# A change to a kernel

A Trainium2 kernel in Tile. Each change is traced through the code before it is run; then its result is given, and at the end why.

## The inputs

From the reference program:

~~~python
D_MODEL = 1024
BATCH = 1
SEQ = 256
DEPTH = 2
MIX_A = D_MODEL // 2
RET_HEADS = 4
RET_HEAD_DIM = (D_MODEL - MIX_A) // RET_HEADS
RET_WIDTH = RET_HEADS * RET_HEAD_DIM
IN_COLS = 2 * MIX_A + 4 * RET_WIDTH
CONV_WIDTH = 31
RET_CHUNK = 128
ROPE_BASE = 10000.0
S5_GROUP = 16
S5_GROUPS = D_MODEL // S5_GROUP
S5_STATE = 64
D_FF = 4 * D_MODEL
N_EVEN = (DEPTH + 1) // 2
N_ODD = DEPTH // 2
EPS = 1e-6
DEPTH_2 = 1
MEM_LEN = 256
GLA_HEADS = 4
GLA_DK = 64
GLA_DV = 128
GLA_RANK = 16
GLA_TAU = 16.0
GLA_CHUNK = 64
GLA_QK = GLA_HEADS * GLA_DK
GLA_V = GLA_HEADS * GLA_DV
FOX_HEADS = 4
FOX_HD = 128
FOX_W = FOX_HEADS * FOX_HD
FOX_BLOCK = 128
MEM_HEADS = 4
MEM_HD = 128
MEM_W = MEM_HEADS * MEM_HD
N_BRANCH = 3
BRANCH_W = 512
D_FF_2 = -(-8 * D_MODEL // (3 * 256)) * 256
IN_SIZES = (GLA_QK, GLA_QK, GLA_V, GLA_V, GLA_RANK,
            FOX_W, FOX_W, FOX_W, FOX_HEADS,
            MEM_W,
            N_BRANCH * D_MODEL)
IN_WIDTH = sum(IN_SIZES)
def setup_inputs(seed=0):
    out = dict(first_inputs(seed))
    for name, value in second_inputs(seed + 1).items():
        if name != "x":
            out[name + "_2"] = value
    return out
def setup_inputs(seed=0):
    import zlib
    import numpy as np
    out = dict(_drawn_inputs(seed))
    spreads = {}
    factors = {'conv_b': 8.0,
     'cln_g': 5.587,
     'cln_b': 8.0,
     's5_lam_re': 64.0,
     'g_mix_2': 3.464,
     'b_gla_a_2': 3.838,
     'g_gla_out_2': 8.0,
     'b_fox_f_2': 5.384,
     'g_fox_q_2': 8.0,
     'g_fox_k_2': 23.315,
     'g_mem_2': 8.0,
     'g_mem_q_2': 8.0,
     'g_mem_k_2': 8.0,
     'b_gate_2': 2.913,
     'g_ffn_2': 11.907}
    for name, (base, spread) in spreads.items():
        noise = np.random.default_rng([zlib.crc32(name.encode()), seed]).standard_normal(out[name].shape)
        drawn = base * np.exp(spread * noise) if base else spread * noise
        out[name] = jnp.asarray(drawn.astype(out[name].dtype))
    for name, factor in factors.items():
        out[name] = (out[name] * factor).astype(out[name].dtype)
    return out
~~~

## The kernel

This version passes the check below. Parts that the changes do not touch are left out, as marked.

~~~python
import math
from contextlib import ExitStack, contextmanager
import numpy as np
import concourse.bass as bass
from concourse import mybir
F32 = mybir.dt.float32
F32R = mybir.dt.float32r
U8 = mybir.dt.uint8
I32 = mybir.dt.int32
AF = mybir.ActivationFunctionType
ALU = mybir.AluOpType
MT = bass.MemoryType
T = 256
# ... lines 14 to 30 left out
    fox = np.zeros((128, 1), np.float32)
# ... lines 32 to 64 left out
    bc = []
# ... lines 66 to 74 left out
def constants():
# ... lines 76 to 84 left out
    G = np.exp(lg[:, None, None] * dist) * 128 ** -0.5
    G = G.reshape(4, 2, 128, T).transpose(2, 0, 1, 3).reshape(128, 2048)
    ident = np.eye(128)
# ... lines 88 to 92 left out
    const = np.concatenate([ident, cosT, sinT, G, scan, causal, sel.reshape(128, 512)], 1).astype(np.float32)
    s, c = np.arange(128)[:, None], np.arange(128)[None, :]
# ... lines 95 to 104 stand in the diff
    def sb(self, shape, dt=F32, tag=None):
# ... lines 106 to 113 stand in the diff
        w = self.wr.tile([128, 2048], F32, name=self.name("w"), tag="w")[:, :kn * n].rearrange("p (k n) -> p k n", n=n)
        self.nc.sync.dma_start(w, src)
        return w
    def split(self, w, kn, n):
        hi = self.wh.tile([128, 2048], F32R, name=self.name("hi"), tag="hi")[:, :kn * n].rearrange("p (k n) -> p k n", n=n)
        lo = self.wh.tile([128, 2048], F32R, name=self.name("lo"), tag="lo")[:, :kn * n].rearrange("p (k n) -> p k n", n=n)
        self.nc.scalar.activation(hi, w, AF.Copy)
        self.nc.vector.tensor_tensor(lo, w, hi.bitcast(F32), op=ALU.subtract)
        return hi, lo
    def piece(self, name, j, k0=0, kn=8, n=256):
        src = self.I[name][j][:, k0:k0 + kn, :]
        return self.split(self.load(src, kn, n), kn, n)
    def hilo(self, hi, lo, h):
        self.nc.scalar.activation(hi, h, AF.Copy)
        self.nc.vector.tensor_tensor(lo, h, hi.bitcast(F32), op=ALU.subtract)
    def mm3(self, ps, sh, sl, mh, ml, start, stop):
        mm = self.nc.tensor.matmul
        mm(ps, sh, mh, start=start, stop=False, skip_group_check=True)
        mm(ps, sh, ml, start=False, stop=False, skip_group_check=True)
        mm(ps, sl, mh, start=False, stop=stop, skip_group_check=True)
    def lin(self, ps, W, act, ks, start=True, stop=True, cols=(0, 1)):
        for n, (k, ka) in enumerate(ks):
            for ci, c in enumerate(cols):
                s = slice(c * 128, c * 128 + 128)
                self.mm3(ps[:, ci], W[0][:, k, s], W[1][:, k, s], act[0][:, ka], act[1][:, ka],
                         start and n == 0 and ci == 0, stop and n == len(ks) - 1 and ci == len(cols) - 1)
    def lin_tok(self, ps, W, act):
        for k in range(8):
            for c in range(2):
                s = slice(c * 128, c * 128 + 128)
                self.mm3(ps[:, c], act[0][:, k, s], act[1][:, k, s], W[0][:, k], W[1][:, k],
                         k == 0 and c == 0, k == 7 and c == 1)
    def rsqrt(self, r, ms):
        nc = self.nc
        shape = list(r.shape)
# ... lines 149 to 155 left out
    def rms(self, x):
        nc = self.nc
        acc = None
        for i in range(4):
            sq = self.sb([128, 2, T])
            nc.scalar.activation(sq, x[:, 2 * i:2 * i + 2], AF.Square)
            if acc is not None:
                nc.vector.tensor_tensor(sq, sq, acc, op=ALU.add)
            acc = sq
        ps = self.ps()
        for c in range(2):
            nc.tensor.matmul(ps[:, :T], self.inv1024, acc[:, c], start=c == 0, stop=c == 1)
        r = self.sb([128, T])
        self.rsqrt(r, ps[:, :T])
        return r
    def col(self, name, i=0, n=1):
        a = VEC[name][0] + i
        return self.vec[:, a:a + n]
    def normed(self, x, r, g, shift=None):
        nc = self.nc
        hh, hl = self.sb([128, 8, T], F32R, "h"), self.sb([128, 8, T], F32R, "h")
        for c in range(8):
            h = self.sb([128, T])
            nc.vector.scalar_tensor_tensor(h, x[:, c], g[:, c:c + 1], r, op0=ALU.mult, op1=ALU.mult)
            if shift is None:
                self.hilo(hh[:, c], hl[:, c], h)
            else:
                nc.scalar.activation(hh[:, c], h, AF.Identity, bias=shift[:, c:c + 1])
                nc.vector.scalar_tensor_tensor(hl[:, c], h, shift[:, c:c + 1], hh[:, c].bitcast(F32), op0=ALU.add, op1=ALU.subtract)
        return hh, hl
    def dump(self, name, ap):
        if name in self.dbg:
            self.nc.sync.dma_start(self.dbg[name], ap)
    def setup(self):
# ... lines 190 to 192 left out
        self.ident = self.keep([128, 128], "ident")
# ... lines 194 to 207 left out
        self.crep = self.keep([128, 8, 32], "crep")
        nc.vector.tensor_scalar_mul(self.crep, a[:, :, None].to_broadcast([128, 8, 32]), 0.5)
# ... lines 210 to 216 stand in the diff
            for q in range(4):
                nc.tensor.matmul(ps[32 * q:32 * q + 32], self.crep[:, k], w[:, 512 * q:512 * q + 512], start=k == 0, stop=k == 7,
                                 tile_position=(0, 32 * q))
            yield
        t = self.sb([128, 512])
        nc.vector.transpose(t, ps)
        nc.vector.tensor_tensor(self.mod[l][:, 16 * grp:16 * grp + 16], t.rearrange("p (c i) -> p c i", i=32)[:, :, 0],
                                self.col("ada_b", 48 * l + 16 * grp, 16), op=ALU.add)
        yield
    def modv(self, l, which):
        return self.mod[l][:, 8 * which:8 * which + 8]
    def modg(self, l, which, norm):
        g = self.keep([128, 8], self.name("modg"))
        self.nc.vector.scalar_tensor_tensor(g, self.modv(l, which), 1.0, self.col("norm_g", 16 * l + 8 * norm, 8),
                                            op0=ALU.add, op1=ALU.mult)
        return g
    def residual(self, x, j, ps, gate):
        for c in range(2):
            n = 2 * j + c
            self.nc.vector.scalar_tensor_tensor(x[:, n], ps[:, c], gate[:, n:n + 1], x[:, n], op0=ALU.mult, op1=ALU.add)
    @contextmanager
    def phase(self, **bufs):
        old = dict(self.pools)
        with ExitStack() as es:
            for t, b in bufs.items():
# ... lines 242 to 251 stand in the diff
        nc.gpsimd.memset(apad[:, :, 271:288], 0.0)
        cw = self.sb([128, 124])
# ... lines 254 to 261 stand in the diff
        acc = self.sb([128, 4, T])
# ... lines 263 to 266 left out
        def conv(n):
            for _ in range(n):
                if not taps:
                    return
                tau, ch = taps.pop(0)
                w = cw[:, 31 * ch + tau:31 * ch + tau + 1]
                src = apad[:, ch, tau:tau + T]
                if tau == 0:
# ... lines 275 to 290 stand in the diff
                nc.vector.tensor_tensor(t1, ps, bc(cst[:, 0], slice(0, 128)), op=ALU.mult)
                nc.vector.tensor_tensor(t2[lo], ps[hi], bc(cst[:, 1], hi), op=ALU.mult)
                nc.vector.tensor_tensor(t2[hi], ps[lo], bc(cst[:, 1], lo), op=ALU.mult)
                nc.vector.tensor_tensor(dst[:, 2 * j:2 * j + 2], t1, t2, op=ALU.add)
                conv(16)
            qk.append(dst)
        q, k = qk
# ... lines 298 to 327 stand in the diff
            nc.vector.tensor_tensor(r, r, po, op=ALU.mult)
            nc.vector.tensor_tensor(r, r, gs, op=ALU.mult)
# ... lines 330 to 335 stand in the diff
        xc = acc
        nc.vector.tensor_tensor(xc, acc, mu[:, None, :].to_broadcast([128, 4, T]), op=ALU.subtract)
        var = self.ps()[:, :T]
        for ch in range(4):
# ... lines 340 to 347 left out
        for ch in range(4):
            z, t = self.sb([128, T]), self.sb([128, T])
            nc.vector.tensor_tensor(z, xc[:, ch], r, op=ALU.mult)
            nc.vector.tensor_scalar(z, z, cg[:, ch:ch + 1], cg[:, 4 + ch:5 + ch], op0=ALU.mult, op1=ALU.add)
            nc.scalar.activation(t, z, AF.Tanh)
            nc.vector.scalar_tensor_tensor(t, t, 1.0, z, op0=ALU.add, op1=ALU.mult)
# ... lines 354 to 365 stand in the diff
            hid[q] = hh, hl
            for j in range(4):
                ps = self.pair()
                self.lin(ps, self.piece(f"fc1_{l}", 4 * q + j), h, K8)
                r = self.sb([128, 2, T])
# ... lines 371 to 383 stand in the diff
                fc1(q + 1)
            fc2(q)
    def tiny(self, shape=(128, 64), dt=F32):
        self.nt = getattr(self, "nt", 0) + 1
        return self.prep.tile(list(shape), dt, name=f"tiny{self.nt}")
    def cmul(self, eng, o, a, b, t):
        tt = eng.tensor_tensor
        tt(t[0], a[0], b[0], op=ALU.mult)
        tt(t[1], a[1], b[1], op=ALU.mult)
        tt(o[0], t[0], t[1], op=ALU.subtract)
        tt(t[0], a[0], b[1], op=ALU.mult)
        tt(t[1], a[1], b[0], op=ALU.mult)
        tt(o[1], t[0], t[1], op=ALU.add)
    def exp_exact(self, out, z):
# ... lines 398 to 407 left out
        for k in (720, 120, 24, 6, 2, 1):
# ... lines 409 to 429 stand in the diff
        v.tensor_tensor(z, lr, dt, op=ALU.mult)
        self.exp_exact(mag, z)
        yield
# ... lines 433 to 437 left out
        c2 = float(np.float32(2 * math.pi - c1))
# ... lines 439 to 464 stand in the diff
        v.reciprocal(den, den)
        v.tensor_tensor(n, nr, lr, op=ALU.mult)
        v.tensor_tensor(a, ni, li, op=ALU.mult)
        v.tensor_tensor(n, n, a, op=ALU.add)
        v.tensor_tensor(f[0], n, den, op=ALU.mult)
        v.tensor_tensor(n, ni, lr, op=ALU.mult)
# ... lines 471 to 537 stand in the diff
            Bb = [work([128, 4, 16], f"Bb{k}") for k in range(2)]
            Bx = [work([128, 4, 4, 16], f"Bx{k}") for k in range(2)]
            tb = [work([128, 4, 16], f"tb{k}") for k in range(2)]
            self.cmul(nc.gpsimd, Bb, B, [f[k][:, g, None].to_broadcast([128, 4, 16]) for k in range(2)], tb)
            for k in range(2):
# ... lines 543 to 551 stand in the diff
                    nc.tensor.matmul(o[:, 0:128], Bx[k][:, e, 0:2].rearrange("p d c -> p (d c)"), Vf[:, e, k], start=k == 0, stop=k == 1,
# ... lines 553 to 556 left out
            if i % 8 == 0:
                Ks = work([128, 8, 144], "Ks")
            nc.scalar.copy(Ks[:, i % 8], pk[:, 0:144])
            if i % 8 == 7:
                Kd = self.Kd[i // 8].rearrange("(i e) c l -> e c i l", e=4)
                for e in range(4):
                    r0 = 32 * e
                    nc.sync.dma_start(Kd[e, :, :, 128:240], Ks[r0:r0 + 16, :, 0:112])
# ... lines 565 to 583 stand in the diff
            for s4 in range(2):
# ... lines 585 to 588 left out
                src = ps.rearrange("p (s i c) -> p s i c", s=4, i=8)
                if s4:
                    v.tensor_copy(o, src)
# ... lines 592 to 597 stand in the diff
                nc.tensor.transpose(ps[:, 128 * i:128 * i + 128], H2[:, 4 * i4 + i].rearrange("p s c -> p (s c)"), self.ident)
            o = U[:, 4 * i4:4 * i4 + 4].rearrange("p i x -> p (i x)")
            o2 = Ur[:, 4 * i4:4 * i4 + 4].rearrange("p i e j -> p (i e) j")[:, :, ::-1]
# ... lines 601 to 618 stand in the diff
            for s in range(8):
                nc.sync.dma_start(Mt[16 * s:16 * s + 16].rearrange("c i e n -> c (i e) n"),
# ... lines 621 to 675 left out
            if ip % 4 == 3:
                ih = ip // 4
                for t2 in range(2):
                    po = self.ps().rearrange("p (t e j) -> p t e j", t=4, e=4)
                    for t in range(4):
# ... lines 681 to 704 stand in the diff
            h = self.sb([128, T])
            self.nc.vector.scalar_tensor_tensor(h, x[:, c], g[:, c:c + 1], r, op0=ALU.mult, op1=ALU.mult)
            self.nc.scalar.activation(u[:, c % 2, :, c // 2], h.rearrange("p (j s) -> p s j", s=8), AF.Identity, bias=shift[:, c:c + 1])
        return u
# ... lines 709 to 719 left out
            nc.vector.scalar_tensor_tensor(dst[:, 2 * n:2 * n + 2], ps, g, r, op0=ALU.mult, op1=ALU.mult)
# ... lines 721 to 727 stand in the diff
        return r
# ... lines 729 to 735 left out
    def softmax_out(self, po, L, v, hd, qb, nk):
# ... lines 737 to 742 left out
        pt = self.ps()[:, :128 * nk]
# ... lines 744 to 746 left out
        nc.scalar.copy(p, pt)
        for b in range(nk):
# ... lines 749 to 755 stand in the diff
        self.heads(mk, "w_mkv", (0, 1), h, self.col("g_mem_k"))
        self.tok(mv, "w_mkv", (2, 3), h)
        return mk, mv
    def block2(self, x, h, mk, mv):
        nc, v = self.nc, self.nc.vector
        tt = v.tensor_tensor
        K8 = [(k, k) for k in range(8)]
# ... lines 763 to 780 left out
        ps = self.ps()[:, :T]
        W = self.piece("w_small", 0, n=128)
# ... lines 783 to 792 left out
        for b in range(2):
            nc.tensor.transpose(pc[:, 4 * b:4 * b + 4], cum[:, 128 * b:128 * b + 128], self.ident[0:4, 0:4])
        cq = self.sb([128, 2, 4])
# ... lines 796 to 802 stand in the diff
            nc.scalar.activation(la[:, c], pa[:, c], AF.Identity, bias=self.col("b_gla_a", c))
# ... lines 804 to 809 left out
# ... lines 810 to 815 stand in the diff
        v.scalar_tensor_tensor(qi, ps, 0.125, ep, op0=ALU.mult, op1=ALU.mult)
        ps = self.pair()
        self.lin(ps, self.piece("w_in2", 1), h, K8)
        tt(ki, ps, en, op=ALU.mult)
        tt(ko, ps, eo, op=ALU.mult)
# ... lines 821 to 838 left out
        nc.scalar.copy(kt, pT)
        S = self.sb([128, 2, 3, T])
# ... lines 841 to 847 stand in the diff
                    d, e = slice(64 * a, 64 * a + 64), slice(128 * a, 128 * a + 128)
# ... lines 849 to 853 left out
        for c in range(2):
            pg = self.pair()
            self.lin(pg, self.piece("w_in2", 4 + c), h, K8)
            t, gs = self.sb([128, 2, T]), self.sb([128, 2, T])
# ... lines 858 to 864 stand in the diff
                for b in range(2):
                    nc.tensor.matmul(po[:, a, 128 * b:128 * b + 128], gv[:, b, vs], P[:, a, c, b], start=a == 0 and b == 0, stop=False, skip_group_check=True)
                for n in range(1, 4):
                    ts = slice(64 * n, 64 * n + 64)
                    nc.tensor.matmul(po[:, a, ts], S[:, c, n - 1, 128 * a:128 * a + 128], qi[:, c, ts], start=False,
                                     stop=a == 1 and n == 3, skip_group_check=True)
            r = self.headnorm(po)
            for a in range(2):
# ... lines 873 to 884 stand in the diff
# ... lines 885 to 889 left out
                    v.scalar_tensor_tensor(L, pl, cq[:, qb, hd:hd + 1], causal[:, T - nk:], op0=ALU.add, op1=ALU.add)
                    self.softmax_out(po[:, a, 128 * qb:128 * qb + 128], L, fv, hd, qb, qb + 1)
# ... lines 892 to 901 stand in the diff
                    pl = self.ps()[:, :T]
                    nc.tensor.matmul(pl, mq[:, hd, 128 * qb:128 * qb + 128], mk[:, hd], start=True, stop=True)
                    L = self.sb([128, T])
                    nc.scalar.copy(L, pl)
                    self.softmax_out(po[:, a, 128 * qb:128 * qb + 128], L, mv, hd, qb, 2)
# ... lines 907 to 912 stand in the diff
                ps = self.pair()
                self.lin(ps, self.piece("w_in2", 14 + 4 * i + j), h, K8)
# ... lines 915 to 920 stand in the diff
                W = self.piece("w_br", i * 2 + j, kn=4, n=512)
# ... lines 922 to 930 left out
        for j in range(4):
            ps = self.pair()
            self.lin(ps, self.piece("w_out2", j), (mh, ml), K8)
            v.scalar_tensor_tensor(x[:, 2 * j:2 * j + 2], ps, 0.5, x[:, 2 * j:2 * j + 2], op0=ALU.mult, op1=ALU.add)
# ... lines 935 to 941 stand in the diff
            j0, nj = parts[q]
# ... lines 943 to 949 stand in the diff
                nc.scalar.activation(t, pg, AF.Tanh, scale=0.5)
                v.scalar_tensor_tensor(t, t, 1.0, pg, op0=ALU.add, op1=ALU.mult)
# ... lines 952 to 966 left out
    def build(self, stop=None):
        nc = self.nc
        with ExitStack() as es:
# ... lines 970 to 1010 stand in the diff
                for c in range(8):
# ... lines 1012 to 1022 stand in the diff
# ... lines 1023 to 1026 left out
    I = {n[3:-5]: nc.dram_tensor(n, a.shape, mybir.dt.from_np(a.dtype), kind="ExternalInput").ap() for n, a in arrays.items()}
# ... lines 1028 to 1033 left out
~~~

## The check

Each version is built for the chip and then run in the instruction-level simulator with its race detector on. The run must end, and the outputs must be finite and agree with the reference within bounds. A version can fail by a data race, a semaphore race, a deadlock, NaN or inf, wrong values, a read of memory that it has not written, or a refusal by the build. The simulator fills memory that was never written with NaN and refuses most reads of bytes that still belong to an earlier tile. Tile gives a tile its slot at its first write; tiles of one tag take their slots in the order in which the code first writes them, while other ready work may be reordered; a deadlock over slots is found when the kernel is built.

## Change 1, to the kernel above

~~~diff
--- before.py
+++ after.py
@@ -95,10 +95,23 @@
     gm = ((s // 64 == c // 64) & (s <= c)).astype(np.float32)
     return {"const": np.ascontiguousarray(const), "gmask": gm}
 C_ID, C_COS, C_SIN, C_G, C_SCAN, C_CAUSAL, C_SEL = 0, 128, 384, 640, 2688, 2944, 3200
+class Fill:
+    def __init__(self, *gens):
+        self.gens = list(gens)
+    def step(self, n=1):
+        while n and self.gens:
+            try:
+                next(self.gens[0])
+                n -= 1
+            except StopIteration:
+                self.gens.pop(0)
+    def drain(self):
+        self.step(1 << 30)
 class K:
     def __init__(self, tc, I, out, dbg):
         self.tc, self.nc, self.I, self.out, self.dbg = tc, tc.nc, I, out, dbg or {}
         self.n = 0
+        self.mark = lambda label: None
     def name(self, p):
         self.n += 1
         return f"{p}{self.n}"
@@ -106,8 +119,8 @@
         n = int(np.prod(shape[1:])) * (1 if dt == U8 else 4)
         tag = tag or ("s8" if n > 4096 else "s4" if n > 2048 else "s2" if n > 1024 else "s1" if n > 256 else "s0")
         return self.pools[tag].tile(shape, dt, name=self.name(tag), tag=tag)
-    def ps(self, shape=(128, 512)):
-        return self.psum.tile(list(shape), F32, name=self.name("ps"), tag="ps")
+    def ps(self, tag="at"):
+        return self.psum[tag].tile([128, 512], F32, name=self.name(tag), tag=tag)
     def keep(self, shape, name, dt=F32):
         return self.cpool.tile(shape, dt, name=name)
     def load(self, src, kn, n):
@@ -210,7 +223,7 @@
         self.mod = [self.keep([128, 48], f"mod{l}") for l in range(2)]
     def ada(self, l, grp):
         nc = self.nc
-        ps = self.ps()
+        ps = self.ps("f")
         for k in range(8):
             w = self.wr.tile([128, 2048], F32, name=self.name("w"), tag="w")
             nc.sync.dma_start(w, self.I["ada"][l, grp, k])
@@ -242,10 +255,14 @@
                 self.pools[t] = es.enter_context(self.tc.tile_pool(name=self.name("phase"), bufs=b))
             yield
         self.pools = old
-    def pair(self):
-        return self.ps().rearrange("p (c t) -> p c t", c=2)
+    def pair(self, tag="mm"):
+        return self.ps(tag).rearrange("p (c t) -> p c t", c=2)
     def mixer0(self, x, h, fill):
         nc = self.nc
+        piece = self.piece
+        def step_piece(*a):
+            fill.step(self.rate)
+            return piece(*a)
         K8 = [(k, k) for k in range(8)]
         apad = self.sb([128, 4, 288])
         nc.gpsimd.memset(apad[:, :, 0:15], 0.0)
@@ -254,8 +271,8 @@
         nc.vector.tensor_scalar_mul(cw, self.col("conv_w", 0, 124), 0.5)
         for j in range(2):
             pv, pg = self.pair(), self.pair()
-            self.lin(pv, self.piece("w_in", j), h, K8)
-            self.lin(pg, self.piece("w_in", 2 + j), h, K8)
+            self.lin(pv, step_piece("w_in", j), h, K8)
+            self.lin(pg, step_piece("w_in", 2 + j), h, K8)
             t = self.sb([128, 2, T])
             nc.scalar.activation(t, pg, AF.Tanh, scale=0.5)
             nc.vector.scalar_tensor_tensor(apad[:, 2 * j:2 * j + 2, 15:271], t, 1.0, pv, op0=ALU.add, op1=ALU.mult)
@@ -275,16 +292,15 @@
                     nc.vector.tensor_scalar(acc[:, ch], src, w, self.col("conv_b", ch), op0=ALU.mult, op1=ALU.add)
                 else:
                     nc.vector.scalar_tensor_tensor(acc[:, ch], src, w, acc[:, ch], op0=ALU.mult, op1=ALU.add)
+        self.mark("m0.ret")
         cst = self.sb([128, 2, T])
         nc.sync.dma_start(cst, self.I["const"][:, C_COS:C_COS + 512].rearrange("p (a t) -> p a t", a=2))
-        G = self.sb([128, 4, 2, T])
-        nc.sync.dma_start(G, self.I["const"][:, C_G:C_G + 2048].rearrange("p (h m t) -> p h m t", h=4, m=2))
         qk = []
         for s in range(2):
             dst = self.sb([128, 4, T])
             for j in range(2):
                 ps = self.pair()
-                self.lin(ps, self.piece("w_in", 4 + 2 * s + j), h, K8)
+                self.lin(ps, step_piece("w_in", 4 + 2 * s + j), h, K8)
                 t1, t2 = self.sb([128, 2, T]), self.sb([128, 2, T])
                 bc = lambda a, p: a[p][:, None, :].to_broadcast([len(range(*p.indices(128))), 2, T])
                 lo, hi = slice(0, 64), slice(64, 128)
@@ -298,30 +314,32 @@
         v = self.sb([128, 2, 512])
         for j in range(2):
             ps = self.pair()
-            self.lin_tok(ps, self.piece("w_in", 8 + j), h)
+            self.lin_tok(ps, step_piece("w_in", 8 + j), h)
             nc.scalar.copy(v[:, :, 256 * j:256 * j + 256], ps)
             conv(16)
         ch_, cl_ = self.sb([128, 8, T], F32R), self.sb([128, 8, T], F32R)
         for j in range(2):
+            G = self.sb([128, 2, 2, T])
+            nc.sync.dma_start(G, self.I["const"][:, C_G + 1024 * j:C_G + 1024 * j + 1024].rearrange("p (h m t) -> p h m t", h=2, m=2))
             pg = self.pair()
-            self.lin(pg, self.piece("w_in", 10 + j), h, K8)
+            self.lin(pg, step_piece("w_in", 10 + j), h, K8)
             t, gs = self.sb([128, 2, T]), self.sb([128, 2, T])
             nc.scalar.activation(t, pg, AF.Tanh, scale=0.5)
             nc.scalar.mul(gs, pg, 0.5)
             nc.vector.scalar_tensor_tensor(gs, t, 1.0, gs, op0=ALU.add, op1=ALU.mult)
-            po = self.pair()
+            po = self.pair("at")
             for c in range(2):
                 hd = 2 * j + c
-                pS = self.pair()
+                pS = self.pair("at")
                 for m in range(2):
                     nc.tensor.matmul(pS[:, m], k[:, hd, 128 * m:128 * m + 128], q[:, hd], start=True, stop=True)
                 p = self.sb([128, 2, T])
-                nc.vector.tensor_tensor(p, pS, G[:, hd], op=ALU.mult)
+                nc.vector.tensor_tensor(p, pS, G[:, c], op=ALU.mult)
                 for m in range(2):
                     nc.tensor.matmul(po[:, c], v[:, m, 128 * hd:128 * hd + 128], p[:, m], start=m == 0, stop=m == 1)
             sq = self.sb([128, 2, T])
             nc.scalar.activation(sq, po, AF.Square)
-            pm = self.pair()
+            pm = self.pair("at")
             nc.tensor.matmul(pm, self.inv128, sq, start=True, stop=True)
             r = self.sb([128, 2, T])
             self.rsqrt(r, pm)
@@ -330,6 +348,7 @@
             self.hilo(ch_[:, 4 + 2 * j:6 + 2 * j], cl_[:, 4 + 2 * j:6 + 2 * j], r)
             conv(16)
         conv(1000)
+        self.mark("m0.ln")
         mu = self.ps()[:, :T]
         for ch in range(4):
             nc.tensor.matmul(mu, self.inv512, acc[:, ch], start=ch == 0, stop=ch == 3)
@@ -354,12 +373,12 @@
             self.hilo(ch_[:, ch], cl_[:, ch], t)
         for j in range(4):
             ps = self.pair()
-            self.lin(ps, self.piece("w_out", j), (ch_, cl_), [(k, k) for k in (4, 5, 6, 7, 0, 1, 2, 3)])
+            self.lin(ps, step_piece("w_out", j), (ch_, cl_), [(k, k) for k in (4, 5, 6, 7, 0, 1, 2, 3)])
             self.residual(x, j, ps, self.modv(0, 2))
     def ffn(self, x, h, l, fill):
         nc = self.nc
         K8 = [(k, k) for k in range(8)]
-        acc = [self.pair() for _ in range(4)]
+        acc = [self.pair("at") for _ in range(4)]
         hid = {}
         def fc1(q):
             hh, hl = self.sb([128, 8, T], F32R), self.sb([128, 8, T], F32R)
@@ -371,13 +390,13 @@
                 nc.scalar.activation(r, ps, AF.Relu)
                 nc.vector.tensor_tensor(r, r, r, op=ALU.mult)
                 self.hilo(hh[:, 2 * j:2 * j + 2], hl[:, 2 * j:2 * j + 2], r)
-                next(fill, None)
+                fill.step(self.rate)
         def fc2(q):
             for j in range(4):
                 self.lin(acc[j], self.piece(f"fc2_{l}", j, 8 * q), hid[q], K8, start=q == 0, stop=q == 3)
                 if q == 3:
                     self.residual(x, j, acc[j], self.modv(l, 5))
-                next(fill, None)
+                fill.step(self.rate)
         fc1(0)
         for q in range(4):
             if q < 3:
@@ -409,21 +428,31 @@
             v.scalar_tensor_tensor(p, p, 1.0 / k, r, op0=ALU.add, op1=ALU.mult)
         v.tensor_scalar(sc, n, 8388608.0, 1065353216.0, op0=ALU.mult, op1=ALU.add)
         v.scalar_tensor_tensor(out, p, 1.0, sc.bitcast(F32), op0=ALU.add, op1=ALU.mult)
-    def s5_prep(self, eng):
+    def powers(self, PW, u, n, t):
+        nc, v = self.nc, self.nc.vector
+        nc.gpsimd.memset(PW[0][:, 0], 1.0)
+        nc.gpsimd.memset(PW[1][:, 0], 0.0)
+        for k in range(2):
+            nc.scalar.copy(PW[k][:, 1], u[k])
+        m = 1
+        while m < n:
+            bc = [PW[k][:, m:m + 1].to_broadcast([128, m, 64]) for k in range(2)]
+            self.cmul(v, [PW[k][:, m + 1:2 * m + 1] for k in range(2)], [PW[k][:, 1:m + 1] for k in range(2)], bc, [t[k][:, :m] for k in range(2)])
+            m *= 2
+    def s5_prep(self, ev, ew):
         nc, I, v = self.nc, self.I, self.nc.vector
         dram = lambda shape, n: self.dram.tile(list(shape), F32, name=n)
         self.Wd = [dram([128, 4, 256], f"Wd{i}") for i in range(16)]
         self.Vd = [dram([128, 4, 256], f"Vd{i}") for i in range(16)]
         self.Kd = [dram([32, 16, 240], f"Kd{i}") for i in range(2)]
-        self.Ed = dram([128, 2, 64, 32], "Ed")
-        Qd = dram([2, 8, 64, 128], "Qd")
+        self.Ed = [dram([128, 2, 16, 32], f"Ed{i}") for i in range(4)]
+        work = lambda shape, tag: self.prep.tile(shape, F32, name=self.name(tag), tag=tag)
         lr, li, ls = self.tiny(), self.tiny(), self.tiny()
         nc.sync.dma_start(lr, I["lam_re"])
         nc.sync.dma_start(li, I["lam_im"])
         for d in range(2):
             src = I["lstep"][d]
             nc.sync.dma_start(ls[64 * d:64 * d + 64], bass.AP(tensor=src.tensor, offset=src.offset, ap=[[0, 64], [1, 64]]))
-        work = lambda shape, tag: self.prep.tile(shape, F32, name=self.name(tag), tag=tag)
         v.tensor_scalar_min(lr, lr, -1e-4)
         dt, mag, z, th, n, a = (self.tiny() for _ in range(6))
         self.exp_exact(dt, ls)
@@ -439,26 +468,21 @@
         for cc in (c1, c2, 2 * math.pi - c1 - c2):
             v.scalar_tensor_tensor(th, n, -cc, th, op0=ALU.mult, op1=ALU.add)
         v.tensor_scalar(th, th, -3.1415925, 3.1415925, op0=ALU.max, op1=ALU.min)
-        u = [self.tiny(), self.tiny()]
+        u, ab = [self.tiny(), self.tiny()], [self.tiny(), self.tiny()]
         hp = self.tiny([128, 1])
         v.memset(hp, math.pi / 2)
         nc.scalar.activation(u[1], th, AF.Sin)
         nc.scalar.activation(a, th, AF.Abs)
         nc.scalar.activation(u[0], a, AF.Sin, scale=-1.0, bias=hp[:, 0:1])
-        PW = [self.tiny([128, 9, 64]) for _ in range(2)]
-        t = [work([128, 8, 64], "tv0"), work([128, 8, 64], "tv1")]
-        nc.gpsimd.memset(PW[0][:, 0], 1.0)
-        nc.gpsimd.memset(PW[1][:, 0], 0.0)
         for k in range(2):
-            v.tensor_tensor(PW[k][:, 1], mag, u[k], op=ALU.mult)
-        for m in (1, 2, 4):
-            bc = [PW[k][:, m:m + 1].to_broadcast([128, m, 64]) for k in range(2)]
-            self.cmul(v, [PW[k][:, m + 1:2 * m + 1] for k in range(2)], [PW[k][:, 1:m + 1] for k in range(2)], bc, [t[k][:, :m] for k in range(2)])
+            v.tensor_tensor(ab[k], mag, u[k], op=ALU.mult)
+        PW = [work([128, 9, 64], w) for w in ("V", "W")]
+        t = [work([128, 8, 64], "tw0"), work([128, 8, 64], "tw1")]
+        self.powers(PW, ab, 8, t)
         yield
-        den, f = self.tiny(), [self.tiny(), self.tiny()]
-        nr = self.tiny()
-        v.tensor_scalar_sub(nr, PW[0][:, 1], 1.0)
-        ni = PW[1][:, 1]
+        den, f, nr = self.tiny(), [self.tiny(), self.tiny()], self.tiny()
+        v.tensor_scalar_sub(nr, ab[0], 1.0)
+        ni = ab[1]
         v.tensor_tensor(den, lr, lr, op=ALU.mult)
         v.tensor_tensor(n, li, li, op=ALU.mult)
         v.tensor_tensor(den, den, n, op=ALU.add)
@@ -471,67 +495,51 @@
         v.tensor_tensor(a, nr, li, op=ALU.mult)
         v.tensor_tensor(n, n, a, op=ALU.subtract)
         v.tensor_tensor(f[1], n, den, op=ALU.mult)
-        q0 = [work([128, 8, 64], f"qw{k}") for k in range(2)]
+        q0 = [work([128, 8, 64], f"tv{k}") for k in range(2)]
         bc = [f[k][:, None, :].to_broadcast([128, 8, 64]) for k in range(2)]
         self.cmul(v, q0, [PW[k][:, 0:8] for k in range(2)], bc, t)
+        Q, PV = ([self.tiny([128, 8, 64]) for _ in range(2)] for _ in range(2))
         for k in range(2):
-            q = work([128, 8, 64], "bw0")
-            nc.scalar.copy(q[64:128], q0[k][64:128])
-            nc.scalar.copy(q[0:64], q0[k][0:64, ::-1])
-            ps = self.ps()
-            for b in range(4):
-                nc.tensor.transpose(ps[:, 128 * b:128 * b + 128], q[:, 2 * b:2 * b + 2].rearrange("p s g -> p (s g)"), self.ident)
-            qs = work([128, 4, 128], "bw1")
-            nc.scalar.copy(qs.rearrange("p b x -> p (b x)"), ps)
-            nc.sync.dma_start(Qd[k].rearrange("(b s) g x -> (s g) b x", s=2), qs)
-        yield
-        PV = [self.tiny([128, 8, 64]) for _ in range(2)]
-        for k in range(2):
+            nc.scalar.copy(Q[k][0:64], q0[k][0:64, ::-1])
+            nc.scalar.copy(Q[k][64:128], q0[k][64:128])
             nc.scalar.copy(PV[k][0:64], PW[k][0:64, 1:9])
             nc.scalar.copy(PV[k][64:128], PW[k][64:128, 8:0:-1])
         yield
-        ph = []
-        for m in range(8):
-            if m >= 3:
-                ph.append(u)
+        for m in range(3):
             w = [self.tiny(), self.tiny()]
             self.cmul(v, w, u, u, [den, nr])
             u = w
-        for b in range(4):
-            g = slice(16 * b, 16 * b + 16)
-            E = work([128, 2, 16, 32], ("V", "W")[b % 2])
-            nc.gpsimd.memset(E[:, 0, :, 0], 1.0)
-            nc.gpsimd.memset(E[:, 1, :, 0], 0.0)
-            for k in range(2):
-                v.tensor_copy(E[:, k, :, 1], ph[0][k][:, g])
-            for n in range(1, 5):
-                m = 1 << n
-                te = [work([128, 16, 16], f"tv{k}") for k in range(2)]
-                self.cmul(eng, [E[:, k, :, m:2 * m] for k in range(2)], [E[:, k, :, 0:m] for k in range(2)],
-                          [ph[n][k][:, g, None].to_broadcast([128, 16, m]) for k in range(2)], [te[k][:, :, :m] for k in range(2)])
-            nc.sync.dma_start(self.Ed[:, :, g], E)
-            yield
+        e8 = [work([128, 9, 64], w) for w in ("Ks", "Wt")]
+        self.powers(e8, u, 8, t)
+        e4 = [work([128, 5, 64], f"tv{k}") for k in range(2)]
+        self.powers(e4, [e8[k][:, 8] for k in range(2)], 4, t)
         v.tensor_tensor(mag, mag, mag, op=ALU.mult)
         v.tensor_tensor(mag, mag, mag, op=ALU.mult)
         self.rho = self.keep([128, 64], "rho")
         v.tensor_tensor(self.rho, mag, mag, op=ALU.mult)
+        yield
+        for b in range(4):
+            g = slice(16 * b, 16 * b + 16)
+            E = work([128, 2, 16, 4, 8], ("V", "W")[b % 2])
+            te = [work([128, 16, 4, 8], f"tw{k}") for k in range(2)]
+            hi = [e4[k][:, 0:4, g].rearrange("p a g -> p g a")[:, :, :, None].to_broadcast([128, 16, 4, 8]) for k in range(2)]
+            lo = [e8[k][:, 0:8, g].rearrange("p a g -> p g a")[:, :, None, :].to_broadcast([128, 16, 4, 8]) for k in range(2)]
+            self.cmul(v, [E[:, 0], E[:, 1]], hi, lo, te)
+            nc.sync.dma_start(self.Ed[b].rearrange("p k g j -> p (k g j)"), E.rearrange("p k g a b -> p (k g a b)"))
+            yield
+        fl = lambda a: a.rearrange("p g t c -> p g (t c)")
         for i in range(16):
             g = slice(4 * i, 4 * i + 4)
-            V = work([128, 4, 2, 8, 16], "V")
-            tv = [work([128, 4, 8, 16], f"tv{k}") for k in range(2)]
             bc = self.prep.tile([128, 4, 4, 16], F32, name=self.name("bc"), tag="bc", bufs=2)
             nc.sync.dma_start(bc.rearrange("p a g c -> p (a g c)"), I["bc"][:, i].rearrange("p a n -> p (a n)"))
             B, C = (bc[:, 0], bc[:, 2]), (bc[:, 1], bc[:, 3])
-            cb = [C[k][:, :, None, :].to_broadcast([128, 4, 8, 16]) for k in range(2)]
-            pb = [PV[k][:, :, g].rearrange("p t g -> p g t")[:, :, :, None].to_broadcast([128, 4, 8, 16]) for k in range(2)]
-            tt = eng.tensor_tensor
-            tt(tv[0], cb[0], pb[0], op=ALU.mult)
-            tt(tv[1], cb[1], pb[1], op=ALU.mult)
-            tt(V[:, :, 0], tv[0], tv[1], op=ALU.subtract)
-            tt(tv[0], cb[1], pb[0], op=ALU.mult)
-            tt(tv[1], cb[0], pb[1], op=ALU.mult)
-            fl = lambda a: a.rearrange("p g t c -> p g (t c)")
-            v.scalar_tensor_tensor(fl(V[:, :, 1]), fl(tv[0]), -1.0, fl(tv[1]), op0=ALU.mult, op1=ALU.subtract)
+            ob = [4, 8, 16]
+            over = lambda x: [x[k][:, :, None, :].to_broadcast([128, 4, 8, 16]) for k in range(2)]
+            pw = lambda x: [x[k][:, :, g].rearrange("p t g -> p g t")[:, :, :, None].to_broadcast([128, 4, 8, 16]) for k in range(2)]
+            V = work([128, 4, 2, 8, 16], "V")
+            tv = [work([128, 4, 8, 16], f"tv{k}") for k in range(2)]
+            self.cmul(ev, [V[:, :, 0], V[:, :, 1]], over(C), pw(PV), tv)
+            nc.scalar.mul(fl(V[:, :, 1]), fl(V[:, :, 1]), -1.0)
             Vf = V.rearrange("p g r t c -> p g r (t c)")
             nc.sync.dma_start(self.Vd[i].rearrange("p g n -> p (g n)"), V.rearrange("p g r t c -> p (g r t c)"))
             yield
@@ -543,9 +551,9 @@
                 nc.gpsimd.memset(Bx[k], 0.0)
                 nc.gpsimd.tensor_copy(Bx[k][0:64, :, 0], Bb[k][0:64])
                 nc.gpsimd.tensor_copy(Bx[k][64:128, :, 1], Bb[k][64:128])
-                for n in (2, 3):
-                    nc.gpsimd.tensor_scalar_mul(Bx[k][:, :, n], Bb[k], 1.0 - 2.0 * k)
-            pk = self.ps()
+                for m in (2, 3):
+                    nc.gpsimd.tensor_scalar_mul(Bx[k][:, :, m], Bb[k], 1.0 - 2.0 * k)
+            pk = self.ps("f")
             for e in range(4):
                 o = pk[32 * e:32 * e + 32]
                 for k in range(2):
@@ -565,19 +573,18 @@
                     nc.sync.dma_start(Kd[e, :, :, 0:112], Ks[r0 + 16:r0 + 32, :, 16:128])
                     nc.sync.dma_start(Kd[e, :, :, 112:128], Ks[r0:r0 + 16, :, 128:144])
             yield
-            qw = [work([128, 4, 128], f"qw{k}") for k in range(2)]
-            bw = [work([128, 4, 128], f"bw{k}") for k in range(2)]
+            Wn = work([128, 2, 4, 8, 16], "W")
+            tw = [work([128, 4, 8, 16], f"tw{k}") for k in range(2)]
+            self.cmul(ew, [Wn[:, 0], Wn[:, 1]], over(B), pw(Q), tw)
+            W = work([128, 4, 2, 128], "Wt")
             for k in range(2):
-                src = Qd[k, :, g]
-                nc.sync.dma_start(qw[k], bass.AP(tensor=src.tensor, offset=src.offset, ap=[[8192, 8], [0, 16], [1, 512]]))
-                src = I["bw_" + ("re", "im")[k]][:, 512 * i:512 * i + 512]
-                nc.sync.dma_start(bw[k], bass.AP(tensor=src.tensor, offset=src.offset, ap=[[0, 8], [8192, 16], [1, 512]]))
-            W = work([128, 4, 2, 128], "W")
-            tw = [work([128, 4, 128], f"tv{k}") for k in range(2)]
-            self.cmul(eng, [W[:, :, 0], W[:, :, 1]], qw, bw, tw)
+                pt = self.ps("f")
+                for e in range(4):
+                    nc.tensor.transpose(pt[:, 128 * e:128 * e + 128], Wn[:, k, e].rearrange("p s c -> p (s c)"), self.ident)
+                nc.scalar.copy(W[:, :, k], pt.rearrange("p (e x) -> p e x", e=4))
             nc.sync.dma_start(self.Wd[i].rearrange("p g n -> p (g n)"), W.rearrange("p g r x -> p (g r x)"))
             yield
-    def s5(self, x, u, l=1):
+    def s5(self, x, u, fill, l=1):
         nc, v = self.nc, self.nc.vector
         H2 = self.sb([128, 16, 8, 16])
         for ih in range(2):
@@ -592,6 +599,7 @@
                 else:
                     nc.scalar.copy(o, src)
         U, Ur = self.sb([128, 16, 128]), self.sb([128, 16, 4, 32])
+        fill.step(1)
         for i4 in range(4):
             ps = self.ps()
             for i in range(4):
@@ -601,18 +609,18 @@
             v.tensor_copy(o, ps)
             nc.scalar.copy(o2, ps.rearrange("p (x j) -> p x j", j=32))
         Y = self.sb([128, 8, 16, 16])
-        y = self.sb([128, 8, T])
-        yv = y.rearrange("p (e h) (j t) -> p h e t j", h=2, t=8)
         zh, zl = self.sb([128, 8, T], F32R, "h"), self.sb([128, 8, T], F32R, "h")
+        self.mark("s5.loop")
         for ip in range(8):
-            Wt = self.wr.tile([128, 2, 4, 2, 2, 64], F32, name=self.name("w"), tag="w")
-            Vt = self.wr.tile([128, 2, 4, 2, 128], F32, name=self.name("w"), tag="w")
-            Mt = self.sb([128, 2, 4, 128])
-            Et = self.sb([128, 2, 8, 32])
-            dm = self.sb([128, 8, 32])
+            tab = lambda shape, tag: self.tabs.tile(shape, F32, name=self.name(tag), tag=tag)
+            Wt = tab([128, 2, 4, 2, 2, 64], "Wt")
+            Vt = tab([128, 2, 4, 2, 128], "Vt")
+            Mt = tab([128, 2, 4, 128], "Mt")
+            Et = tab([128, 2, 8, 32], "Et")
+            dm = tab([128, 8, 32], "dm")
             for i in range(2):
                 nc.sync.dma_start(Wt[:, i].rearrange("p e r d q -> p (e r d q)"), self.Wd[2 * ip + i].rearrange("p g n -> p (g n)"))
-            nc.sync.dma_start(Et, self.Ed[:, :, 8 * ip:8 * ip + 8])
+            nc.sync.dma_start(Et, self.Ed[ip // 2][:, :, 8 * (ip % 2):8 * (ip % 2) + 8])
             nc.gpsimd.memset(dm[:, :, 0], 0.0)
             nc.gpsimd.tensor_copy(dm[:, :, 1:], self.rho[:, 8 * ip:8 * ip + 8, None].to_broadcast([128, 8, 31]))
             src = self.Kd[ip // 4][8 * (ip % 4):8 * (ip % 4) + 8]
@@ -681,24 +689,28 @@
                         src = Y[:, 4 * t2 + t, 8 * ih:8 * ih + 8].rearrange("p i c -> p (i c)")
                         nc.tensor.transpose(po[:, t].rearrange("p e j -> p (e j)"), src, self.ident)
                     for e in range(4):
-                        ts = slice(4 * t2, 4 * t2 + 4)
-                        v.scalar_tensor_tensor(yv[:, ih, e, ts], u[:, ih, ts, e], self.col("s5_d", 2 * e + ih), po[:, :, e], op0=ALU.mult, op1=ALU.add)
+                        ut = u[:, ih, 4 * t2:4 * t2 + 4, e]
+                        v.scalar_tensor_tensor(ut, ut, self.col("s5_d", 2 * e + ih), po[:, :, e], op0=ALU.mult, op1=ALU.add)
+                nc.scalar.activation(u[:, ih], u[:, ih], AF.Gelu_apprx_tanh)
                 for e in range(4):
-                    ch = 2 * e + ih
-                    nc.scalar.activation(y[:, ch], y[:, ch], AF.Gelu_apprx_tanh)
-                    self.hilo(zh[:, ch], zl[:, ch], y[:, ch])
-        self.dump("z", y)
+                    self.hilo(zh[:, 2 * e + ih].rearrange("p (t j) -> p t j", t=8), zl[:, 2 * e + ih].rearrange("p (t j) -> p t j", t=8), u[:, ih, :, e])
+            fill.step(1)
+        self.mark("glu")
         hg = self.keep([128, 8], "hgate")
         v.tensor_scalar_mul(hg, self.modv(l, 2), 0.5)
         ks = [(k, k) for k in (0, 2, 4, 6, 1, 3, 5, 7)]
         for j in range(4):
-            pa, pb = self.pair(), self.pair()
+            pa, pb = self.pair(), self.pair("f")
             self.lin(pa, self.piece("glu_a", j), (zh, zl), ks)
             self.lin(pb, self.piece("glu_b", j), (zh, zl), ks)
             t = self.sb([128, 2, T])
             nc.scalar.activation(t, pb, AF.Tanh, scale=0.5)
             v.scalar_tensor_tensor(t, t, 1.0, pa, op0=ALU.add, op1=ALU.mult)
-            self.residual(x, j, t, hg)
+            for c in range(2):
+                n = 2 * j + c
+                xv = x[:, n].rearrange("p (j t) -> p t j", t=8)
+                v.scalar_tensor_tensor(xv, t[:, c].rearrange("p (t j) -> p t j", t=8), hg[:, n:n + 1], xv, op0=ALU.mult, op1=ALU.add)
+            fill.step(3)
     def modulated(self, x, r, g, shift):
         u = self.sb([128, 2, 8, 4, 32])
         for c in (0, 2, 4, 6, 1, 3, 5, 7):
@@ -721,7 +733,7 @@
     def headnorm(self, ps):
         sq = self.sb([128, 2, T])
         self.nc.scalar.activation(sq, ps, AF.Square)
-        pm = self.pair()
+        pm = self.pair("at")
         self.nc.tensor.matmul(pm, self.inv128, sq, start=True, stop=True)
         r = self.sb([128, 2, T])
         self.rsqrt(r, pm)
@@ -749,7 +761,7 @@
             nc.tensor.matmul(po, v[:, b, 128 * hd:128 * hd + 128], p[:, 128 * b:128 * b + 128], start=b == 0, stop=b == nk - 1)
     def memory(self):
         nc = self.nc
-        mk, mv = self.sb([128, 4, T]), self.sb([128, 2, 512])
+        mk, mv = self.keep([128, 4, T], "mk"), self.keep([128, 2, 512], "mv")
         m = self.sb([128, 8, T])
         nc.sync.dma_start(m, self.I["mem"])
         h = self.normed(m, self.rms(m), self.col("g_mem", 0, 8))
@@ -796,7 +808,7 @@
         nc.scalar.copy(cq, pc[:, 0:8].rearrange("p (b h) -> p b h", b=2))
         ncum = self.sb([4, T])
         v.tensor_scalar_mul(ncum, cum, -1.0)
-        pa = self.pair()
+        pa = self.pair("at")
         la, cm, ep, en, eo, qi = (self.sb([128, 2, T], tag="l2") for _ in range(6))
         for c in range(2):
             nc.tensor.matmul(pa[:, c], wa2[:, 128 * c:128 * c + 128], ga1, start=True, stop=True)
@@ -810,6 +822,7 @@
         c64 = cm.rearrange("p c (n t) -> p (c n) t", t=64)
         tt(eo.rearrange("p c (n t) -> p (c n) t", t=64), c64[:, :, 63:64].to_broadcast([128, 8, 64]), c64, op=ALU.subtract)
         nc.scalar.activation(eo, eo, AF.Exp)
+        self.mark("b2.gla")
         ki, ko = en, eo
         ps = self.pair()
         self.lin(ps, self.piece("w_in2", 0), h, K8)
@@ -841,7 +854,7 @@
         nc.gpsimd.memset(S, 0.0)
         for n in range(3):
             rows = slice(64 * (n % 2), 64 * (n % 2) + 64)
-            pC = self.pair()
+            pC = self.pair("at")
             for c in range(2):
                 nc.tensor.matmul(pC[:, c], kt[rows, c, n // 2], gv[rows, n // 2, 256 * c:256 * c + 256], start=True, stop=True)
                 for a in range(2):
@@ -858,7 +871,7 @@
             nc.scalar.activation(t, pg, AF.Tanh, scale=0.5)
             nc.scalar.mul(gs, pg, 0.5)
             v.scalar_tensor_tensor(gs, t, 1.0, gs, op0=ALU.add, op1=ALU.mult)
-            po = self.pair()
+            po = self.pair("at")
             for a in range(2):
                 hd = 2 * c + a
                 vs = slice(128 * hd, 128 * hd + 128)
@@ -873,12 +886,13 @@
                 v.scalar_tensor_tensor(r[:, a], po[:, a], self.col("g_gla_out", 2 * c + a), r[:, a], op0=ALU.mult, op1=ALU.mult)
             tt(r, r, gs, op=ALU.mult)
             self.hilo(ys[0][0][:, 2 * c:2 * c + 2], ys[0][1][:, 2 * c:2 * c + 2], r)
+        self.mark("b2.fox")
         fq, fk, fv = self.sb([128, 4, T]), self.sb([128, 4, T]), self.sb([128, 2, 512])
         self.heads(fq, "w_in2", (6, 7), h, gq[:, 0:1])
         self.heads(fk, "w_in2", (8, 9), h, self.col("g_fox_k"))
         self.tok(fv, "w_in2", (10, 11), h)
         for c in range(2):
-            po = self.pair()
+            po = self.pair("at")
             for a in range(2):
                 hd = 2 * c + a
                 for qb in range(2):
@@ -892,10 +906,11 @@
             o = self.sb([128, 2, T])
             v.tensor_copy(o, po)
             self.hilo(ys[1][0][:, 2 * c:2 * c + 2], ys[1][1][:, 2 * c:2 * c + 2], o)
+        self.mark("b2.cross")
         mq = self.sb([128, 4, T])
         self.heads(mq, "w_in2", (12, 13), h, gq[:, 1:2])
         for c in range(2):
-            po = self.pair()
+            po = self.pair("at")
             for a in range(2):
                 hd = 2 * c + a
                 for qb in range(2):
@@ -907,6 +922,7 @@
             o = self.sb([128, 2, T])
             v.tensor_copy(o, po)
             self.hilo(ys[2][0][:, 2 * c:2 * c + 2], ys[2][1][:, 2 * c:2 * c + 2], o)
+        self.mark("b2.gates")
         gates = [self.sb([128, 8, T]) for _ in range(3)]
         for i in range(3):
             for j in range(4):
@@ -915,6 +931,7 @@
                 for c in range(2):
                     n = 2 * j + c
                     nc.scalar.activation(gates[i][:, n], ps[:, c], AF.Tanh, scale=0.5, bias=hb[:, 8 * i + n:8 * i + n + 1])
+        self.mark("b2.branch")
         mh, ml = self.sb([128, 8, T], F32R, "h"), self.sb([128, 8, T], F32R, "h")
         for n, i in enumerate((0, 1, 2)):
             for j in range(2):
@@ -935,7 +952,7 @@
     def swiglu(self, x, h):
         nc, v = self.nc, self.nc.vector
         K8 = [(k, k) for k in range(8)]
-        acc = [self.pair() for _ in range(4)]
+        acc = [self.pair("at") for _ in range(4)]
         hid = {}
         parts = ((0, 4), (4, 4), (8, 3))
         def up(q):
@@ -943,7 +960,7 @@
             hh, hl = self.sb([128, 8, T], F32R), self.sb([128, 8, T], F32R)
             hid[q] = hh, hl
             for j in range(nj):
-                pg, pu = self.pair(), self.pair()
+                pg, pu = self.pair(), self.pair("f")
                 self.lin(pg, self.piece("w_gate", j0 + j), h, K8)
                 self.lin(pu, self.piece("w_up", j0 + j), h, K8)
                 t = self.sb([128, 2, T])
@@ -970,41 +987,53 @@
             pool = lambda n, b, **kw: es.enter_context(self.tc.tile_pool(name=n, bufs=b, **kw))
             self.cpool = pool("const", 1)
             self.wr, self.wh = pool("wr", 3), pool("wh", 2)
-            self.psum = pool("psum", 8, space=MT.PSUM)
-            self.pools = {t: pool(t, b) for t, b in (("h", 2), ("s2", 9), ("s1", 7), ("s0", 8))}
+            self.psum = {t: pool("ps" + t, b, space=MT.PSUM) for t, b in (("mm", 2), ("at", 4), ("f", 2))}
+            self.pools = {t: pool(t, b) for t, b in (("h", 2), ("s2", 7), ("s1", 7), ("s0", 8))}
             self.dram = pool("dram", 1, space=MT.DRAM)
-            nofill = iter(())
+            self.rate = 2
             self.setup()
             x = self.keep([128, 8, T], "x")
             nc.sync.dma_start(x, self.I["x"])
             with self.tc.tile_pool(name="prep", bufs=1) as self.prep:
-                prep = self.s5_prep(nc.vector)
-                with self.phase(s8=4, s4=4):
-                    r = self.rms(x)
-                    for _ in self.ada(0, 0):
-                        pass
-                    h = self.normed(x, r, self.modg(0, 1, 0), self.modv(0, 0))
-                    for g in (1, 2):
-                        for _ in self.ada(0, g):
-                            pass
-                    self.mixer0(x, h, nofill)
+                prep = self.s5_prep(nc.gpsimd, nc.vector)
+                with self.phase(s8=3, s4=5):
+                    self.mark("mem+ada0")
+                    ada = Fill(self.ada(0, 0))
+                    ada.step(4)
+                    mk, mv = self.memory()
+                    ada.drain()
+                    self.mark("norm0")
+                    h = self.normed(x, self.rms(x), self.modg(0, 1, 0), self.modv(0, 0))
+                    self.mark("mixer0")
+                    ada = Fill(self.ada(0, 1), self.ada(0, 2))
+                    self.mixer0(x, h, ada)
+                    ada.drain()
                     self.dump("x1", x)
                 with self.phase(s8=4):
+                    self.mark("norm0f")
                     h = self.normed(x, self.rms(x), self.modg(0, 4, 1), self.modv(0, 3))
-                    self.ffn(x, h, 0, nofill)
+                    self.mark("ffn0")
+                    fill = Fill(prep, self.ada(1, 0))
+                    self.ffn(x, h, 0, fill)
+                    self.mark("drain0")
+                    fill.drain()
                     self.dump("x2", x)
-                for g in range(3):
-                    for _ in self.ada(1, g):
-                        pass
-                for _ in prep:
-                    pass
-            with self.phase(s8=6, s4=2):
-                u = self.modulated(x, self.rms(x), self.modg(1, 1, 0), self.modv(1, 0))
-                self.s5(x, u)
+            with self.phase(s8=4):
+                with self.tc.tile_pool(name="tabs", bufs=2) as self.tabs:
+                    self.mark("norm1")
+                    ada = Fill(self.ada(1, 1), self.ada(1, 2))
+                    u = self.modulated(x, self.rms(x), self.modg(1, 1, 0), self.modv(1, 0))
+                    self.mark("s5")
+                    self.s5(x, u, ada)
+                    ada.drain()
                 self.dump("x3", x)
+            self.rate = 1
             with self.phase(s8=4):
+                self.mark("norm1f")
                 h = self.normed(x, self.rms(x), self.modg(1, 4, 1), self.modv(1, 3))
-                self.ffn(x, h, 1, nofill)
+                self.mark("ffn1")
+                self.ffn(x, h, 1, Fill())
+                self.mark("normf")
                 self.dump("x4", x)
                 r = self.rms(x)
                 g = self.col("norm_f", 0, 8)
@@ -1012,11 +1041,14 @@
                     nc.vector.scalar_tensor_tensor(x[:, c], x[:, c], g[:, c:c + 1], r, op0=ALU.mult, op1=ALU.mult)
                 self.dump("x5", x)
             with self.phase(s8=4, s4=12, l2=6):
-                mk, mv = self.memory()
+                self.mark("norm2")
                 h = self.normed(x, self.rms(x), self.col("g_mix", 0, 8))
+                self.mark("block2")
                 self.block2(x, h, mk, mv)
             with self.phase(s8=4):
+                self.mark("norm2f")
                 h = self.normed(x, self.rms(x), self.col("g_ffn", 0, 8))
+                self.mark("swiglu")
                 self.swiglu(x, h)
 def kernel(**inputs):
     import concourse.bacc as bacc
~~~

### Trace

1. Hunks in order:
- `Fill` drives generators. `ps(tag="at")` replaces the 8-bank pool by "mm" 2, "at" 4, "f" 2. `ada` uses "f".
- mixer0: `step_piece` runs fill, and `G` becomes two [128,2,2,T] tiles in s4.
- ffn: four "at" accumulators, with fill steps.
- `powers`; s5_prep has new tags, four `Ed`, and W by PE transpose.
- s5: `tabs` pool, `u` updated in place, permuted `zh`/`zl`, residual through a view.
- memory: `mk`, `mv` move to the const pool. block2 and swiglu: bank tags.
- build: s2 9→7, s8/s4 counts, order of memory, ada and prep.

2. PSUM count: 2+4+2 = 8 banks, the whole 16 KiB. ffn holds all four "at" banks from `fc2(0)` to q=3. Does anything inside ask for "at"? fc1 uses `self.pair()` = "mm". Prep takes `self.ps("f")` for `pk` and `pt`, and ada takes "f". Nothing printed asks for "at", so no slot cycle. swiglu adds `pu` in "f" and has no fill.

3. "f" in the GLU: `pb` plus an open ada tile make two. ada(1,1) is finished by then and ada(1,2) owns one bank, so each next `pb` takes the bank the previous one leaves. ada's group shares its bank with no other tile, so no other `start` clears its bits.

4. Other banks. mixer0 j=0 writes `pv`, `pg` in both "mm" banks; j=1 waits for the reads by `tanh` and `scalar_tensor_tensor`, which depend on nothing later. The retention loop holds `po`, one or two `pS`, then `pm`: at most 4 of "at". block2 attention holds `po`, `pl`, `pt`. These close.

5. Fill timing against `self.mod`. One ada yields 8 times in the k loop and once after the write of `mod`, so 9 steps. mixer0 reads `modv(0, 2)`, in columns 16:24, group 1. Calls before the first residual: 4+4+2+2+1 = 13, at rate 2 = 26 steps, above 18. In s5, `hg` reads `modv(1, 2)`, group 1 of layer 1. Steps before it: one after `U, Ur`, eight in the ip loop, total 9. Does the ninth include the write? The eighth `next` stops at the k=7 yield, and the ninth runs transpose and add, then yields. It is written, with no spare step. Group 0 of layer 1 is finished by `fill.drain()`; `modg(0, 4, 1)` follows `ada.drain()`.

6. mixer0 slots. s8: `apad` (4608 B), `ch_`, `cl_` = 3 of 3. s4: `acc`, `q`, `k`, `v`, `G` = 5 of 5. The second `G` waits for the last `tensor_tensor(p, pS, G[:, c])` of j=0, which needs no second `G`. Index: old `G[:, hd]`, hd=2j+c, is at offset 512·hd; new offset 1024j+512c is the same.

7. Powers. n=8: m=1 writes 2, m=2 writes 3..4, m=4 writes 5..8; entry 0 comes from memset, 1 from copy. The [128,9,64] tiles are fully written. n=4: up to index 4 of 5. Temporaries `t[k][:, :m]` are at most 4 of 8. Outputs and inputs do not overlap.

8. Phases. Three squarings give u^8, as old ph[0]. `e8[b]` = u^(8b), `e4[a]` = u^(64a), so E at 8a+b is u^(8(8a+b)), n=0, 17 and 31 included. Loads: ip=0 takes Ed[0] 0:8, ip=3 Ed[1] 8:16, ip=7 Ed[3] 8:16, equal to 8·ip of 64.

9. Prep tags with one buffer. PW sits in V/W until the PV copies, then E takes V/W. `q0` in tv0/tv1 is read by the Q copies before `e4` takes them. `t` in tw0/tw1 is last used by `powers(e4...)`, before `te`. `e8` in Ks/Wt is read by the four E products, before `Ks` and `W`. Does anything read an old tile after replacement? `ni` is now `ab[1]`, and Q and PV are their own tiles. Closed.

10. Tables. V: imaginary = C0·P1 + C1·P0, then ×−1, the old −tv0−tv1. W: old rows are (s,c), values Q[s,g,x]·B[c,g,x]. New `Wn[x,k,g,s,c]` is B·Q, transposed to [(s c), x] at columns 128e, and copied to `W[:, :, k]`, matching `(g r x)`. The raw B in `bc` also feeds `Bb`; its host packing against `bw_*` is in left-out lines. GpSimd operands are all SBUF; PSUM `pt` is read by ScalarE, which is legal.

11. s5 slots. s8=4: `u`, `H2`, `U`, `Ur`; `Y` is fifth. `H2` is last read by the transposes into U/Ur before the loop, so Y follows. The old `y` is gone. Whether lines 621 to 675 need an s4 tile or more than four "at" banks is not printed.

12. In-place `u`: ih=0 is overwritten at ip=3, when later trips take U and Ur. `ut` is [128,4,32], like `po[:, :, e]`. Gelu runs after both t2. `zh` columns are (t j) and the residual reads x as "p (j t) -> p t j", so token 8j+t meets column 32t+j. The GLU mixes channels only, and `hg` is per channel. Values agree.

13. Space. mixer0 phase against the passing code: s2 −4096, s8 −8192, s4 +4096, mk/mv +8192, prep about −2560 (tinies −2048, PW −4608, Q +4096): smaller. s5: pools 97,280 + s8 32,768 + tabs 2·23,552 = 177,152 plus const, with slack. block2: net +4096. wr 24,576, wh 32,768, h 16,384, s2 14,336, s1 7,168, s0 at most 2,048, s8 32,768, s4 49,152, l2 12,288 = 191,488. Const: x 8192, mk/mv 8192, visible small tiles and vectors about 5 KB, so about 213,100 with s0 at its ceiling, against about 208 KiB. s0 tiles seen here are well under 256 B (`cq` is 32 B), which takes off over a thousand bytes. It likely fits, but the left-out sizes decide.

14. Weighing: the riskiest new access is the read of `mod` by `hg`, closed by the ninth `fill.step(1)`. What stays open includes block2's space, the s5 middle and the host packing of step 10. No printed line shows a failure; the forecast is a pass, with a build refusal as next likeliest.

Verdict before the run: it passes the check (chance of passing: 77 in 100).

### Result

The version passed the check.

## Why change 1 passed

A near version read memory that it had not written, or went out of bounds:

~~~text
RuntimeError: Attempt to read data for sbuf tensor mod1_108 (id: 17) accessed memory that's uninitialized
~~~

From that version to this one:

~~~diff
--- before.py
+++ after.py
@@ -711,5 +711,5 @@
                 xv = x[:, n].rearrange("p (j t) -> p t j", t=8)
                 v.scalar_tensor_tensor(xv, t[:, c].rearrange("p (t j) -> p t j", t=8), hg[:, n:n + 1], xv, op0=ALU.mult, op1=ALU.add)
-            fill.step(1)
+            fill.step(3)
     def modulated(self, x, r, g, shift):
         u = self.sb([128, 2, 8, 4, 32])
@@ -1022,5 +1022,5 @@
                 with self.tc.tile_pool(name="tabs", bufs=2) as self.tabs:
                     self.mark("norm1")
-                    ada = Fill(self.ada(1, 1))
+                    ada = Fill(self.ada(1, 1), self.ada(1, 2))
                     u = self.modulated(x, self.rms(x), self.modg(1, 1, 0), self.modv(1, 0))
                     self.mark("s5")
@@ -1033,6 +1033,5 @@
                 h = self.normed(x, self.rms(x), self.modg(1, 4, 1), self.modv(1, 3))
                 self.mark("ffn1")
-                ada = Fill(self.ada(1, 2))
-                self.ffn(x, h, 1, ada)
+                self.ffn(x, h, 1, Fill())
                 self.mark("normf")
                 self.dump("x4", x)
~~~

The easiest break is the order between the `ada` generators and the readers of `self.mod`. `ada(l, grp)` writes `self.mod[l][:, 16 * grp:16 * grp + 16]`, so group 2 of layer 1 owns columns 32:48.

Before `ffn1`, `self.modg(1, 4, 1)` reads columns 32:40 through `modv(1, 4)`. `self.modv(1, 3)` reads 24:32, which group 1 writes. Here `ada = Fill(self.ada(1, 1), self.ada(1, 2))` and the `ada.drain()` after `self.s5(x, u, ada)` write all of 16:48 first.

The near version put only `self.ada(1, 1)` in that `Fill`. It created `Fill(self.ada(1, 2))` after the `normed` call that had already read 32:40. Its message names `mod1_108` as uninitialized. It gives no column or instruction, but that read is the one the differing lines leave without an earlier writer. The deciding rule is in the code and the message: Tile orders a read behind a write that the program has already issued and cannot supply a later one.

An earlier reader, `hg`, takes columns 16:24. One `fill.step(1)` before the loop and eight inside it make nine steps. `ada` has eight yields in its k loop and one after the write, so the ninth step performs the write just in time.

On a chip. No chip run of this version is shown, and a pass in the simulator leaves that open.

The trace in hindsight. The forecast was right. Step 5 decided most of it: 13 calls at rate 2 give 26 steps against 18, and nine steps cover `hg`. Step 5 checked `modg(0, 4, 1)` but never the layer 1 reader `modg(1, 4, 1)`, the place where the near version broke, so step 14 named `hg` as riskiest without closing the other read.

The result settles step 13's doubt that block2 fits, which rested on left-out sizes and a guess about s0, and the doubts on lines left out of the s5 middle (step 11) and the host packing (step 10).

To carry over. When generators that write slices of a shared tile are spread over later phases, list every reader of each slice and check that the steps or a drain issued before it include the writing step, in every layer.
